# A change to a kernel

A Trainium2 kernel in Tile. Each change is traced through the code before it is run; then its result is given, and at the end why.

## The reference

~~~python
import numpy as np
def setup_inputs():
    B, S, D = (16, 2048, 1024)
    return {'x': np.random.randn(B, S, D).astype(np.float32), 'w': np.random.randn(D, D).astype(np.float32), 'decay': (0.9 * np.random.rand(D) + 0.05).astype(np.float32)}
def reference(x, w, decay):
    B, S, D = x.shape
    xw = x @ w
    out = np.zeros_like(xw)
    out[:, 0, :] = xw[:, 0, :].copy()
    for t in range(1, S):
        out[:, t, :] = decay[None, :] * out[:, t - 1, :] + xw[:, t, :]
    return out.astype(np.float32)
import numpy as _np_drawn
_drawn = setup_inputs
def setup_inputs():
    _np_drawn.random.seed(47498954)
    return _drawn()
~~~

## The kernel

This version passes the check below.

~~~python
import dataclasses
from contextlib import ExitStack
import concourse.bass as bass
import concourse.tile as tile
from concourse import mybir
from concourse._compat import with_exitstack
from concourse.masks import make_identity
FP32 = mybir.dt.float32
BF16 = mybir.dt.bfloat16
ALU = mybir.AluOpType
def _ap(ap_obj: bass.AP, new_ap, extra_offset=0):
    return dataclasses.replace(
        ap_obj,
        ap=[list(p) for p in new_ap],
        offset=ap_obj.offset + extra_offset,
    )
@with_exitstack
def kernel_body(
    ctx: ExitStack,
    tc: tile.TileContext,
    x: bass.AP,
    w: bass.AP,
    decay: bass.AP,
    out: bass.AP,
):
    nc = tc.nc
    pin = tc.keep_in_program_order
    B, S, D = x.shape
    assert w.shape == (D, D)
    NQ = 4
    P = 32
    CQ = D // NQ
    K = CQ // P
    M = K // 2
    TL = 512
    NJ = TL // P
    NC = S // TL
    R = K // 2
    CH = D // 2
    CR = CH // NQ
    const = ctx.enter_context(tc.tile_pool(name="const", bufs=1))
    sb = ctx.enter_context(tc.tile_pool(name="sb", bufs=1))
    psp = ctx.enter_context(tc.tile_pool(name="psp", bufs=1, space=bass.MemoryType.PSUM))
    turns = {}
    def ring(pool, name, count, shape, dtype=FP32):
        i = turns[name] = turns.get(name, -1) + 1
        return pool.tile(shape, dtype, name=f"{name}{i % count}")
    def quad(q):
        return slice(q * P, (q + 1) * P)
    chunks = [(b, c * TL) for b in range(B) for c in range(NC)]
    nch = len(chunks)
    groups = [[c, c + 1] for c in range(0, nch, 2)]
    for g in groups:
        assert chunks[g[0]][0] == chunks[g[1]][0]
    dec = const.tile([128, K], FP32, name="dec")
    dec2 = psp.tile([128, 512], FP32, name="dec2")
    wsb = const.tile([128, K, K, NQ, P], BF16, name="wsb")
    wcols = wsb.rearrange("p k (h r) q i -> p k h q r i", h=2)
    def ot_tile(nj):
        return ring(sb, "ot", 4, [128, nj, CR])
    xb_of = {}
    xw_of = {}
    xt_of = {}
    def load(c, q, j0=0, j1=NJ):
        b, t0 = chunks[c]
        if c not in xb_of:
            xb_of[c] = ring(sb, "xb", 3, [128, NJ, CQ], BF16)
        pin(nc.gpsimd.dma_start(
            out=xb_of[c][quad(q), j0:j1],
            in_=_ap(x, [[D, P], [P * D, j1 - j0], [1, CQ]],
                    (b * S + t0 + j0 * P) * D + q * CQ)))
    def turn(c, j0=0, j1=NJ):
        if c not in xw_of:
            xw_of[c] = ring(sb, "xw", 2, [128, M, NJ, P, 2], BF16)
        src = xb_of[c][:, j0:j1].rearrange("p j c -> p (j c)").bitcast(FP32)
        dst = xw_of[c].rearrange("p m j i e -> p (m j i e)").bitcast(FP32)
        pin(nc.vector.transpose(
            out=dst.rearrange("p (m j i) -> p j m i", m=M, i=P)[:, j0:j1],
            in_=src.rearrange("p (j m c) -> p j m c", m=M, c=P)))
    def part(c, copy, m0, m1, j0=0, j1=NJ):
        if c not in xt_of:
            xt_of[c] = ring(sb, "xt", 5, [128, M, 2, TL], BF16)
        src = xw_of[c][:, m0:m1, j0:j1].rearrange("p m j i e -> p m e (j i)")
        pin(copy(out=xt_of[c][:, m0:m1, :, j0 * P:j1 * P], in_=src))
    def matmul(ps, n, k, xt, t0=0, t1=TL, start=0):
        pin(nc.tensor.matmul(
            out=ps[:, t0:t1],
            lhsT=wsb[:, k, n].rearrange("p q i -> p (q i)"),
            rhs=xt[:, k // 2, k % 2, t0:t1],
            start=(k == 0 and t0 == start),
            stop=(k == K - 1),
        ))
    last = {}
    class Tile:
        def __init__(self, g, n, ps, ot):
            self.b, self.t0 = chunks[g[0]]
            self.T = TL * len(g)
            self.n, self.ps, self.ot = n, ps, ot
            self.final = g == [nch - 1]
            if len(g) == 2:
                self.paired = n % R != R - 1
            else:
                self.paired = n % 2 == 0 and not (self.final and n == K - 2)
            self.so = ring(sb, "so", 4, [128, 2 * TL + 2])
            self.prev = None if self.t0 == 0 else last[n]
            if self.t0 + self.T < S:
                last[n] = const.tile([128, 1], FP32, name=f"keep{n}", bufs=2)
                self.keep = last[n]
            else:
                self.keep = None
        def decayed(self, src):
            h = ring(sb, "h", 4, [128, TL])[:, 0:self.T // 2]
            pin(nc.scalar.activation(
                out=h, in_=src, func=mybir.ActivationFunctionType.Copy,
                scale=dec[:, self.n:self.n + 1]))
            return h
        def pair(self):
            if not self.paired:
                return
            T = self.T
            self.xs = ring(sb, "xs", 3, [128, 2 * TL])[:, 0:T]
            pin(nc.scalar.copy(out=self.xs, in_=self.ps))
            g = self.decayed(self.ps[:, 0:T:2])
            if self.prev is None:
                pin(nc.gpsimd.memset(self.so[:, 1:2], 0.0))
            else:
                pin(nc.scalar.copy(out=self.so[:, 1:2], in_=self.prev))
            pin(nc.gpsimd.tensor_tensor(
                out=self.xs[:, 1:T:2], in0=g, in1=self.xs[:, 1:T:2], op=ALU.add))
        def scan(self):
            T, n, so = self.T, self.n, self.so
            if self.paired:
                pin(nc.vector.tensor_tensor_scan(
                    out=so[:, 3:T + 2:2],
                    data0=dec2[:, n:n + 1].to_broadcast([128, T // 2]),
                    data1=self.xs[:, 1:T:2],
                    initial=0.0 if self.prev is None else self.prev,
                    op0=ALU.mult,
                    op1=ALU.add,
                ))
            else:
                parts = self.ps if isinstance(self.ps, tuple) else (self.ps,)
                size = T // len(parts)
                before = 0.0 if self.prev is None else self.prev
                for i, ps in enumerate(parts):
                    t = 2 + i * size
                    pin(nc.vector.tensor_tensor_scan(
                        out=so[:, t:t + size],
                        data0=dec[:, n:n + 1].to_broadcast([128, size]),
                        data1=ps,
                        initial=before,
                        op0=ALU.mult,
                        op1=ALU.add,
                    ))
                    before = so[:, t + size - 1:t + size]
        def complete(self):
            T, so = self.T, self.so
            if self.paired:
                h = self.decayed(so[:, 1:T + 1:2])
                pin(nc.gpsimd.tensor_tensor(
                    out=so[:, 2:T + 2:2], in0=h, in1=self.xs[:, 0:T:2], op=ALU.add))
            if self.keep is not None:
                pin(nc.scalar.copy(out=self.keep, in_=so[:, T + 1:T + 2]))
        def back(self):
            T, n = self.T, self.n
            pin(nc.vector.transpose(
                out=self.ot[:, :, n % R * P:(n % R + 1) * P],
                in_=self.so[:, 2:T + 2].rearrange("p (i t) -> p i t", t=P)))
            if self.final:
                if n % 2:
                    self.store(n - 1, n + 1)
            elif n % R == R - 1:
                self.store(n + 1 - R, n + 1)
        def store(self, n0, n1):
            c0 = n0 % R * P
            size = (n1 - n0) * P
            for q in (0, 2, 1, 3):
                pin(nc.sync.dma_start(
                    out=_ap(out, [[D, P], [P * D, self.T // P], [1, size]],
                            (self.b * S + self.t0) * D + n0 // R * CH + q * CR + c0),
                    in_=self.ot[quad(q), :, c0:c0 + size]))
    room = [ot_tile(2 * NJ).rearrange("p j c -> p (j c)") for _ in range(2)]
    size = M * CH
    stage = {(0, 0): room[0][:, 0:size],
             (0, 1): room[0][:, size:size * 3 // 2].bitcast(BF16),
             (1, 0): room[1][:, 0:size // 2].bitcast(BF16),
             (1, 1): room[1][:, size // 2:size].bitcast(BF16)}
    def load_w(queue, h, e):
        for q in range(NQ):
            pin(queue.dma_start(
                out=stage[h, e][quad(q)].rearrange("p (m d) -> p m d", m=M),
                in_=_ap(w, [[2 * D, P], [2 * P * D, M], [1, CH]],
                        (q * CQ + e) * D + h * CH)))
    def settle(h, e, m, copy):
        src = stage[h, e][:, m * CH:(m + 1) * CH]
        pin(copy(out=wcols[:, 2 * m + e, h],
                 in_=src.rearrange("p (q r i) -> p q r i", q=NQ, r=R)))
    idle = const.tile([128, TL], BF16, name="idle")
    spare = ring(psp, "spare", 1, [128, TL])
    rows = const.tile([128, 2, P], FP32, name="rows")
    pin(nc.vector.memset(idle, 0.0))
    pin(nc.vector.memset(rows, 0.0))
    for _ in range(34):
        pin(nc.tensor.matmul(out=spare, lhsT=idle[:, 0:128], rhs=idle, start=True, stop=True))
    H = NJ // 2
    halves = ((0, H), (H, NJ))
    load_w(nc.sync, 0, 0)
    for q in range(NQ):
        pin(nc.sync.dma_start(
            out=rows[q * P:q * P + R],
            in_=_ap(decay, [[P, R], [CH, 2], [1, P]], q * CR)))
    for j0, j1 in halves:
        for q in range(NQ):
            load(0, q, j0, j1)
    load_w(nc.gpsimd, 0, 1)
    for j0, j1 in halves:
        for q in range(NQ):
            load(1, q, j0, j1)
    load_w(nc.gpsimd, 1, 0)
    load_w(nc.gpsimd, 1, 1)
    for q in range(NQ):
        load(2, q)
    def enter(c, j0, j1):
        turn(c, j0, j1)
        part(c, nc.vector.tensor_copy, 0, 2, j0, j1)
        part(c, nc.scalar.copy, 2, M, j0, j1)
    for e in range(2):
        for m in range(M):
            settle(0, e, m, nc.vector.tensor_copy if m < M // 2 else nc.scalar.copy)
        if e == 0:
            for j0, j1 in halves:
                enter(0, j0, j1)
    cols = const.tile([128, 2, P], FP32, name="cols")
    pin(nc.vector.transpose(out=cols, in_=rows))
    pin(nc.vector.tensor_copy(
        out=dec.rearrange("p (h r) -> p h r", h=2), in_=cols[:, :, 0:R]))
    pin(nc.vector.tensor_tensor(out=dec2[:, 0:K], in0=dec, in1=dec, op=ALU.mult))
    for j0, j1 in halves:
        enter(1, j0, j1)
    for m in range(M):
        settle(1, 0, m, nc.vector.tensor_copy)
    agenda = {}
    loads = []
    def at(step, f, *args):
        agenda.setdefault(step, []).append(lambda: f(*args))
    def turn_and_load(c):
        turn(c)
        if 2 <= c < nch - 3:
            loads.extend((c + 3, q) for q in range(NQ))
    for m in range(M):
        at(0, settle, 1, 1, m, nc.vector.tensor_copy)
    steps = {2: (3, 3, 4), 3: (4, 5, 5), 4: (7, 8, 10)}
    for gi, g in enumerate(groups):
        for l, c in enumerate(g):
            if c > 1:
                ahead = (-7, -6, -4) if l else (-11, -10, -8)
                when = steps.get(c, [gi * K + s for s in ahead])
                at(when[0], turn_and_load, c)
                at(when[1], part, c, nc.scalar.copy, 0, 2)
                at(when[2], part, c, nc.scalar.copy, 2, M)
    waiting = []
    def behind(new):
        if new is not None:
            new.pair()
        before = waiting[-1] if waiting else None
        if before is not None and before.paired:
            before.scan()
        if new is not None and not new.paired:
            new.scan()
        if before is not None:
            before.complete()
        waiting.append(new)
        if len(waiting) == 4:
            waiting.pop(0)
        for tl, lag in ((waiting[0] if len(waiting) == 3 else None, True),
                        (before, False)):
            if tl is not None and tl.paired == lag:
                tl.back()
    loads.extend((c, q) for c in (3, 4) for q in range(NQ))
    slots = [(g, n) for g in groups[:-1] for n in range(K)]
    slots += [(groups[-1], n) for n in range(R)]
    slots += [([c], n) for c in groups[-1] for n in range(R, K)]
    for step, (g, n) in enumerate(slots):
        T = TL * len(g)
        if n % R == 0:
            ot = ot_tile(NJ * len(g))
        if step == 0:
            heads = [ring(psp, "ps", 3, [128, T]) for _ in range(3)]
            firsts = [ps[:, 0:TL] for ps in heads] + [spare]
            for j0, j1 in halves:
                for k in range(0, K, 2):
                    for i in range(R):
                        matmul(firsts[i], i, k, xt_of[0], j0 * P, j1 * P)
            for k in range(1, K, 2):
                for i in range(R):
                    matmul(firsts[i], i, k, xt_of[0])
            for j0, j1 in halves:
                for i in range(2):
                    for k in range(K):
                        matmul(heads[i][:, TL:T], i, k, xt_of[1], j0 * P, j1 * P, j0 * P)
        if step < R:
            if n < 3:
                ps, second = heads[n], heads[n][:, TL:T]
            else:
                second = ring(psp, "ps", 3, [128, TL])
                ps = (spare, second)
            if n >= 2:
                for k in range(K):
                    matmul(second, n, k, xt_of[1])
        else:
            if len(g) == 2 or n % R < 3:
                ps = ring(psp, "ps", 3, [128, T])
            else:
                ps = ring(psp, "spare", 1, [128, TL])
            for k in range(K):
                for l, c in enumerate(g):
                    matmul(ps[:, l * TL:(l + 1) * TL], n, k, xt_of[c])
        behind(Tile(g, n, ps, ot))
        for f in agenda.pop(step, []):
            f()
        for _ in range(2 if len(loads) > NQ else 1):
            if loads:
                load(*loads.pop(0))
    behind(None)
    behind(None)
    assert not agenda and not loads
_INS = ['x', 'w', 'decay']
_OUTS = [((16, 2048, 1024), 'float32')]
def kernel(**inputs):
    import numpy as _np
    import concourse.bacc as _bacc
    import concourse.tile as _tile
    from concourse import mybir as _mybir
    from concourse.bass_utils import run_bass_kernel_spmd as _run
    nc = _bacc.Bacc("TRN2", target_bir_lowering=False, num_devices=1)
    arrays, args = {}, []
    for name in _INS:
        a = _np.ascontiguousarray(inputs[name])
        if a.dtype.kind in "iu":
            a = a.astype(_np.int64)
        arrays[f"in_{name}_dram"] = a
        args.append(nc.dram_tensor(f"in_{name}_dram", a.shape, _mybir.dt.from_np(a.dtype), kind="ExternalInput").ap())
    for i, (shape, dtype) in enumerate(_OUTS):
        dt = _mybir.dt.from_np(_np.dtype(dtype))
        args.append(nc.dram_tensor(f"out_{i}_dram", shape, dt, kind="ExternalOutput").ap())
    with _tile.TileContext(nc) as tc:
        kernel_body(tc, *args)
    r = _run(nc, [arrays], core_ids=[0])
    got = tuple(r.results[0][f"out_{i}_dram"] for i in range(len(_OUTS)))
    return got[0]
~~~

## The check

Each version is built for the chip and then run in the instruction-level simulator with its race detector on. The run must end, and the outputs must be finite and agree with the reference within bounds. A version can fail by a data race, a semaphore race, a deadlock, NaN or inf, wrong values, a read of memory that it has not written, or a refusal by the build. The simulator fills memory that was never written with NaN and refuses most reads of bytes that still belong to an earlier tile. Tile gives a tile its slot at its first write; tiles of one tag take their slots in the order in which the code first writes them, while other ready work may be reordered; a deadlock over slots is found when the kernel is built. The race detector takes semaphore waits and drains, with what follows from them, as order. Queue order serves between TensorE's matmuls and transposes, except in the row-tile case below; on another engine it does not order a compute instruction's write after an earlier compute instruction's read, whatever the distance. It also counts as data races, when nothing orders them, two engines on one PSUM bank and 32-partition quadrant, reads included; two matmuls from different row tiles of one tiling mode into one bank and quadrant; and two Pool instructions in which different Q7 cores both read or both write the same 16 partitions, the cores being counted from each operand's start partition. A wait on an engine's compute instruction covers its earlier compute instructions. Most reads of SBUF or PSUM bytes last written under another tensor's name are refused, padding included.

## Change 1, to the kernel above

~~~diff
--- before.py
+++ after.py
@@ -92,15 +92,14 @@
         ))
     last = {}
     class Tile:
-        def __init__(self, g, n, ps, ot):
+        def __init__(self, g, n, ps, ot, there):
             self.b, self.t0 = chunks[g[0]]
             self.T = TL * len(g)
-            self.n, self.ps, self.ot = n, ps, ot
+            self.n, self.ps, self.ot, self.there = n, ps, ot, there
             self.final = g == [nch - 1]
-            if len(g) == 2:
-                self.paired = n % R != R - 1
-            else:
-                self.paired = n % 2 == 0 and not (self.final and n == K - 2)
+            self.paired = n % R != R - 1
+            if len(tiles) in flips or len(tiles) - len(slots) in flips:
+                self.paired = not self.paired
             self.so = ring(sb, "so", 4, [128, 2 * TL + 2])
             self.prev = None if self.t0 == 0 else last[n]
             if self.t0 + self.T < S:
@@ -166,11 +165,11 @@
             pin(nc.vector.transpose(
                 out=self.ot[:, :, n % R * P:(n % R + 1) * P],
                 in_=self.so[:, 2:T + 2].rearrange("p (i t) -> p i t", t=P)))
-            if self.final:
-                if n % 2:
-                    self.store(n - 1, n + 1)
-            elif n % R == R - 1:
-                self.store(n + 1 - R, n + 1)
+            self.there.add(n)
+            size = 2 if self.final and n >= R else R
+            n0 = n // size * size
+            if self.there.issuperset(range(n0, n0 + size)):
+                self.store(n0, n0 + size)
         def store(self, n0, n1):
             c0 = n0 % R * P
             size = (n1 - n0) * P
@@ -181,18 +180,20 @@
                     in_=self.ot[quad(q), :, c0:c0 + size]))
     room = [ot_tile(2 * NJ).rearrange("p j c -> p (j c)") for _ in range(2)]
     size = M * CH
-    stage = {(0, 0): room[0][:, 0:size],
-             (0, 1): room[0][:, size:size * 3 // 2].bitcast(BF16),
-             (1, 0): room[1][:, 0:size // 2].bitcast(BF16),
-             (1, 1): room[1][:, size // 2:size].bitcast(BF16)}
-    def load_w(queue, h, e):
+    stage = {(0, 0, 0): room[0][:, 0:size // 2],
+             (0, 0, M // 2): room[0][:, size // 2:size * 3 // 4].bitcast(BF16),
+             (0, 1, 0): room[0][:, size:size * 3 // 2].bitcast(BF16),
+             (1, 0, 0): room[1][:, 0:size // 2].bitcast(BF16),
+             (1, 1, 0): room[1][:, size // 2:size].bitcast(BF16)}
+    def load_w(queue, h, e, m0=0, m1=M):
         for q in range(NQ):
             pin(queue.dma_start(
-                out=stage[h, e][quad(q)].rearrange("p (m d) -> p m d", m=M),
-                in_=_ap(w, [[2 * D, P], [2 * P * D, M], [1, CH]],
-                        (q * CQ + e) * D + h * CH)))
+                out=stage[h, e, m0][quad(q)].rearrange("p (m d) -> p m d", m=m1 - m0),
+                in_=_ap(w, [[2 * D, P], [2 * P * D, m1 - m0], [1, CH]],
+                        (q * CQ + m0 * 2 * P + e) * D + h * CH)))
     def settle(h, e, m, copy):
-        src = stage[h, e][:, m * CH:(m + 1) * CH]
+        m0 = M // 2 if (h, e) == (0, 0) and m >= M // 2 else 0
+        src = stage[h, e, m0][:, (m - m0) * CH:(m - m0 + 1) * CH]
         pin(copy(out=wcols[:, 2 * m + e, h],
                  in_=src.rearrange("p (q r i) -> p q r i", q=NQ, r=R)))
     idle = const.tile([128, TL], BF16, name="idle")
@@ -204,86 +205,117 @@
         pin(nc.tensor.matmul(out=spare, lhsT=idle[:, 0:128], rhs=idle, start=True, stop=True))
     H = NJ // 2
     halves = ((0, H), (H, NJ))
-    load_w(nc.sync, 0, 0)
+    load_w(nc.sync, 0, 0, 0, M // 2)
     for q in range(NQ):
         pin(nc.sync.dma_start(
             out=rows[q * P:q * P + R],
             in_=_ap(decay, [[P, R], [CH, 2], [1, P]], q * CR)))
-    for j0, j1 in halves:
+    cols = const.tile([128, 2, P], FP32, name="cols")
+    def load_half(i):
         for q in range(NQ):
-            load(0, q, j0, j1)
-    load_w(nc.gpsimd, 0, 1)
-    for j0, j1 in halves:
-        for q in range(NQ):
-            load(1, q, j0, j1)
-    load_w(nc.gpsimd, 1, 0)
-    load_w(nc.gpsimd, 1, 1)
-    for q in range(NQ):
-        load(2, q)
-    def enter(c, j0, j1):
-        turn(c, j0, j1)
-        part(c, nc.vector.tensor_copy, 0, 2, j0, j1)
-        part(c, nc.scalar.copy, 2, M, j0, j1)
-    for e in range(2):
-        for m in range(M):
-            settle(0, e, m, nc.vector.tensor_copy if m < M // 2 else nc.scalar.copy)
-        if e == 0:
-            for j0, j1 in halves:
-                enter(0, j0, j1)
-    cols = const.tile([128, 2, P], FP32, name="cols")
-    pin(nc.vector.transpose(out=cols, in_=rows))
-    pin(nc.vector.tensor_copy(
-        out=dec.rearrange("p (h r) -> p h r", h=2), in_=cols[:, :, 0:R]))
-    pin(nc.vector.tensor_tensor(out=dec2[:, 0:K], in0=dec, in1=dec, op=ALU.mult))
-    for j0, j1 in halves:
-        enter(1, j0, j1)
-    for m in range(M):
-        settle(1, 0, m, nc.vector.tensor_copy)
-    agenda = {}
-    loads = []
-    def at(step, f, *args):
-        agenda.setdefault(step, []).append(lambda: f(*args))
+            load(i // 2, q, *halves[i % 2])
+    def load_part(i):
+        load_w(nc.gpsimd, *((0, 0, M // 2, M), (0, 1), (1, 0), (1, 1))[i])
+    def settle_one(i, copy):
+        settle(i // 8, i // 4 % 2, i % 4, copy)
+    def decays(i):
+        pin(nc.vector.transpose(out=cols, in_=rows))
+        pin(nc.vector.tensor_copy(
+            out=dec.rearrange("p (h r) -> p h r", h=2), in_=cols[:, :, 0:R]))
+        pin(nc.vector.tensor_tensor(out=dec2[:, 0:K], in0=dec, in1=dec, op=ALU.mult))
+    slots = [(g, n) for g in groups[:-1] for n in range(K)]
+    slots += [([c], n) for c in groups[-1] for n in range(K)]
+    tiles = []
     def turn_and_load(c):
         turn(c)
         if 2 <= c < nch - 3:
             loads.extend((c + 3, q) for q in range(NQ))
-    for m in range(M):
-        at(0, settle, 1, 1, m, nc.vector.tensor_copy)
-    steps = {2: (3, 3, 4), 3: (4, 5, 5), 4: (7, 8, 10)}
-    for gi, g in enumerate(groups):
-        for l, c in enumerate(g):
-            if c > 1:
-                ahead = (-7, -6, -4) if l else (-11, -10, -8)
-                when = steps.get(c, [gi * K + s for s in ahead])
-                at(when[0], turn_and_load, c)
-                at(when[1], part, c, nc.scalar.copy, 0, 2)
-                at(when[2], part, c, nc.scalar.copy, 2, M)
-    waiting = []
-    def behind(new):
-        if new is not None:
-            new.pair()
-        before = waiting[-1] if waiting else None
-        if before is not None and before.paired:
-            before.scan()
-        if new is not None and not new.paired:
-            new.scan()
-        if before is not None:
-            before.complete()
-        waiting.append(new)
-        if len(waiting) == 4:
-            waiting.pop(0)
-        for tl, lag in ((waiting[0] if len(waiting) == 3 else None, True),
-                        (before, False)):
-            if tl is not None and tl.paired == lag:
-                tl.back()
-    loads.extend((c, q) for c in (3, 4) for q in range(NQ))
-    slots = [(g, n) for g in groups[:-1] for n in range(K)]
-    slots += [(groups[-1], n) for n in range(R)]
-    slots += [([c], n) for c in groups[-1] for n in range(R, K)]
+    loads = [(c, q) for c in (2, 3, 4) for q in range(NQ)]
+    deeds = {
+        "P": lambda s: tiles[s % len(slots)].pair(),
+        "S": lambda s: tiles[s % len(slots)].scan(),
+        "C": lambda s: tiles[s % len(slots)].complete(),
+        "B": lambda s: tiles[s % len(slots)].back(),
+        "T": turn_and_load,
+        "X": lambda c: part(c, nc.scalar.copy, 0, 2),
+        "Y": lambda c: part(c, nc.scalar.copy, 2, M),
+        "x": lambda c: part(c, nc.vector.tensor_copy, 0, 2),
+        "y": lambda c: part(c, nc.vector.tensor_copy, 2, M),
+        "W": lambda i: settle_one(i, nc.vector.tensor_copy),
+        "w": lambda i: settle_one(i, nc.scalar.copy),
+        "M": load_half,
+        "U": load_part,
+        "E": lambda i: turn(i // 2, *halves[i % 2]),
+        "F": lambda i: part(i // 2, nc.vector.tensor_copy, 0, 2, *halves[i % 2]),
+        "G": lambda i: part(i // 2, nc.scalar.copy, 2, M, *halves[i % 2]),
+        "f": lambda i: part(i // 2, nc.vector.tensor_copy, 2, M, *halves[i % 2]),
+        "D": decays,
+        "L": lambda i: load(*loads.pop(0)) if loads else None,
+    }
+    agenda = {
+        -99: "M0 M1 U0 U1 M2 M3 U2 U3 L L L W0 w1 E0 F0 G0 w3 W2 E1 F1 G1 W4 w5 W6 w7 E2 F2 D G2 E3 F3 G3 W8 W9 W10 W11",
+        0: "w12 L L w13 P0 S0",
+        1: "w14 L P1 L",
+        2: "S1 W15 P2 B0 S2",
+        3: "T2 L S3 C0 C1 C2",
+        4: "L P4 X2 L Y2 L B2 T3 B1 L",
+        5: "P5 C3 X3 L S4",
+        6: "B3 L Y3 S5 L P6 C5 C4 T4",
+        7: "S7 S6 X4 L C7 C6 B5 B4 B7",
+        8: "",
+        9: "P8 B6 S8 P9 L L T5 C8",
+        10: "P10 L L S9 L C9 L B8",
+        11: "X5 S10 L C10 S11 B9",
+        12: "P12 L B11 B10 C11 Y4",
+        13: "P13 S12 T6 Y5 C12 L",
+        14: "S13 P14 C13 L B12 L L",
+        15: "S15 X6 S14 C14 B13",
+        16: "L P16 B14 B15 Y6 L L",
+        -16: "P-16 B-17 S-16 C-16 C-17",
+        -15: "P-15",
+        -14: "S-15 B-18 B-16 P-14",
+        -13: "P-13 S-14 S-13 B-15",
+        -12: "P-12",
+        -11: "B-13 C-15 P-11 S-12 C-13 S-11 C-14 C-12",
+        -10: "P-10 B-14 C-11",
+        -9: "P-9 S-9 B-12",
+        -8: "S-10 P-8 S-8 B-11",
+        -7: "C-10 C-8 C-9 P-7 B-9",
+        -6: "P-6 B-10 S-7 C-7 B-8",
+        -5: "P-5 S-6 S-5",
+        -4: "C-6 B-7 B-5 P-4 B-6",
+        -3: "P-3 S-4 S-3",
+        -2: "P-2 S-2 C-4 C-3 B-4",
+        -1: "B-3 P-1 S-1 B-2 C-5 B-1 C-1 C-2",
+    }
+    flips = (0, 1, -2, -15, -8)
+    later = {10: ["Y4"]}
+    for c in range(5, nch):
+        first = c // 2 * K
+        ahead = (7, 6, 4) if c % 2 else (11, 10, 8)
+        for letter, a in zip("TXY", ahead):
+            later.setdefault(first - a, []).append(f"{letter}{c}")
+    def usual(s):
+        paired = [t.paired for t in tiles]
+        do = [f"P{s}"] if paired[s] else []
+        if paired[s - 1]:
+            do.append(f"S{s - 1}")
+        if not paired[s]:
+            do.append(f"S{s}")
+        do.append(f"C{s - 1}")
+        if paired[s - 2]:
+            do.append(f"B{s - 2}")
+        if not paired[s - 1]:
+            do.append(f"B{s - 1}")
+        return do + later.get(s, []) + ["L"] * (2 if len(loads) > NQ else 1)
+    def perform(do):
+        for deed in do:
+            deeds[deed[0]](int(deed[1:] or 0))
+    perform(agenda[-99].split())
     for step, (g, n) in enumerate(slots):
         T = TL * len(g)
         if n % R == 0:
-            ot = ot_tile(NJ * len(g))
+            ot, there = ot_tile(NJ * len(g)), set()
         if step == 0:
             heads = [ring(psp, "ps", 3, [128, T]) for _ in range(3)]
             firsts = [ps[:, 0:TL] for ps in heads] + [spare]
@@ -295,7 +327,7 @@
                 for i in range(R):
                     matmul(firsts[i], i, k, xt_of[0])
             for j0, j1 in halves:
-                for i in range(2):
+                for i in range(3):
                     for k in range(K):
                         matmul(heads[i][:, TL:T], i, k, xt_of[1], j0 * P, j1 * P, j0 * P)
         if step < R:
@@ -304,7 +336,7 @@
             else:
                 second = ring(psp, "ps", 3, [128, TL])
                 ps = (spare, second)
-            if n >= 2:
+            if n >= 3:
                 for k in range(K):
                     matmul(second, n, k, xt_of[1])
         else:
@@ -315,15 +347,11 @@
             for k in range(K):
                 for l, c in enumerate(g):
                     matmul(ps[:, l * TL:(l + 1) * TL], n, k, xt_of[c])
-        behind(Tile(g, n, ps, ot))
-        for f in agenda.pop(step, []):
-            f()
-        for _ in range(2 if len(loads) > NQ else 1):
-            if loads:
-                load(*loads.pop(0))
-    behind(None)
-    behind(None)
-    assert not agenda and not loads
+        tiles.append(Tile(g, n, ps, ot, there))
+        left = step - len(slots)
+        do = agenda.get(step, agenda.get(left) if left >= -2 * K else None)
+        perform(usual(step) if do is None else do.split())
+    assert not loads
 _INS = ['x', 'w', 'decay']
 _OUTS = [((16, 2048, 1024), 'float32')]
 def kernel(**inputs):
~~~

### Trace

1. The hunks in order.
   - `Tile` takes `there`. `paired` becomes `n % R != R - 1`, toggled by `flips` on the step number.
   - `back` stores once `there` covers a range of columns.
   - `stage`, `load_w` and `settle` split block (0,0) in two: fp32 on sync, bf16 on gpsimd.
   - The prologue, `behind` and the old agenda become the string agenda with `deeds`, `later` and `usual`.
   - The last group runs as two single chunks, so there are 31·8+16 = 264 slots.
   - `heads[2]` gets its second bank at step 0.
   - Tags touched: so(4), xs(3), h(4), ps(3), spare, ot(4), xb(3), xw(2), xt(5), keep(2).

2. Staging. M=4, CH=512, and `room` holds 4096 fp32.
   - (0,0,0) is fp32 0:1024, two m of 512.
   - (0,0,2) is words 1024:1536, which is 1024 bf16, again two m.
   - (0,1,0) is words 2048:3072, which is 2048 bf16.
   - The pieces are disjoint. The source offset `m0 * 2 * P` is 128 rows, which matches m=2 at stride 64.
   - `settle` indexes `m - m0`. The casting loads go out on gpsimd, where the Trainium skill puts DMA casts.

3. Are the weights ready? `settle_one(i)` gives h=i//8, e=i//4%2, m=i%4. The -99 list settles 0 to 11. 12 and 13 come at step 0, 14 at step 1, 15 at step 2. Steps 0–3 need only 0–7, and step 4 is the first to need h=1. `D` precedes S0, so `dec` and `dec2` are written in time.

4. PSUM. `heads[2][:, TL:T]` is a separate bank. Each half issues k=0 with start. The second start clears bits of the whole bank, but by the Trainium skill's PSUM page the data stay, and the first half's sum is already complete. Chunk 1's parts (E2 F2 G2 E3 F3 G3) precede these matmuls. Banks remain 3·2+1+1 = 8.

5. ps reuse.
   - Step 3 takes ps0 after S0; step 4 takes ps1 after S1 (step 2); step 5 takes ps2 after P2; step 6 takes ps0 after S3; step 10 takes ps1 after S7; step 11 takes ps2 after P8 (step 9).
   - In the tail the steps -13, -9, -5 and -1 use spare, each read by its own S in that step.
   - Step -11 reuses the buffer of -15, read by S-15 at -14. Every consumer precedes the reuse.

6. Pairing. Steps 0 and 1 are unpaired by the flip, 2 is paired and 3 is unpaired, so the tuple `(spare, second)` meets the scan branch. In the tail -15, -13, -9, -8, -5, -2 and -1 are unpaired. `len(tiles)` equals the step, because construction precedes `append`. A P on an unpaired tile returns at once.

7. Order inside each tile.
   - Tile 2: P2, S2 at step 2, C2 at 3, B2 at 4. Tile 6: P6, S6, C6, then B6 at 9.
   - C15 is absent. Tile 15 is unpaired and ends its batch, so `keep` is None and that call would do nothing.
   - Step 17 takes over with P17, S16, C16, and B14 and B15 are already done.
   - Step 247 ends with S246, S247, C246, B245. The agenda then supplies B-17, C-17 and B-18.
   - Tail: -12 runs P at -12, S and C at -11, B at -9; -10 runs P, S at -8, C at -7, B at -6; -3 runs P and S at -3, C at -2, B at -1. None is missing, and no needed order is reversed.

8. keep. The keeps of chunk 62 are written by C-16 (step -16), C-15, C-14, C-13 and C-12 (-11), C-11 (-10), C-10 and C-9 (-7). Two buffers per n suffice.

9. xs, in order of paired P calls. The sequence starts 2,4,5,6, so P6 reuses tile 2's after C2 (step 3). P8 follows C4, P10 follows C6 and P16 follows C12. In the tail P-11 follows C-16, P-10 follows C-14, P-7 follows C-12, P-4 follows C-10 and P-3 follows C-7. Each release is earlier in the code.

10. so, slot s%4. P4 comes after B0 and C0, P5 after B1, P6 after B2, S7 after B3. In the tail P-14 follows B-18 within step -14, and P-11 follows C-15 within step -11. S-8 follows B-12, P-3 follows B-7 and S-2 follows B-6. Two places differ: `-10: "P-10 B-14 C-11"` and `-6: "P-6 B-10 S-7 C-7 B-8"`.

11. Does P-10 deadlock? Tile 254 uses so2, and so does tile 250.
   - P-10's scalar copy into `so[:, 1:2]` is the first write, and it waits for B-14, a Vector transpose written later.
   - B-14 needs C-14, whose scalar `decayed` and Pool add stand at step -11, before P-10 on both queues.
   - Vector instructions ahead of B-14 (S-12, S-11) need P-12 and P-11, also earlier.
   - No edge leads from B-14 back to P-10, so per-engine order has no cycle.
   - P-6 behind B-10 is alike: S-10 is at -8 and C-10 at -7.
   - The body of `keep_in_program_order` is not printed. A single order across engines would turn this into a deadlock; per-engine order would not.

12. Loads and turns, xb ring of 3.
   - (3,0) is loaded at step 0 after E0 and E1. Chunk 2 is complete at step 0, before T2 at 3. (3,3) lands at step 3, before T3 at 4. (4,0) follows E2 and E3.
   - (4,3) is popped at the end of step 4, so T4 at 6 is safe. (5,0) is popped after T2. (5,3) is popped at 7, before T5 at 9. (6,3) at 10 precedes T6 at 13. (7,3) at 13 precedes T7 at 17.
   - Step 17 starts with two entries, (9,2) and (9,3). Afterwards one load per step matches one T per four steps.
   - T60 (step 229) pushes the last, chunk 63, drained well before T63 at 241, so `assert not loads` holds.

13. xw and xt. T4 comes after Y2, T5 after Y3 (step 6), T6 at 13 after Y4 at 12, T7 after Y5. X5 at 11 overwrites chunk 0's xt, last used at step 7. X6 at 15 overwrites chunk 1's. Chunks 62 and 63 have T, X, Y at 237/238/240 and 241/242/244, all under `usual`.

14. Stores. For size R the set fills on the fourth back only. For the final n≥4, B-3 completes {4,5} and the later of B-2 and B-1 completes {6,7}. Each column block is stored once. ot slots return four halves later, after their stores.

15. Same-engine reuse, for example S-8 after B-12 on Vector, goes through a tile release. Tile generates the semaphores for those, and the toggles add no new kind of access.

16. Weighing. Order, values and coverage all close. The riskiest access is P-10's first write of so2 ahead of B-14 (with P-6 ahead of B-10). It is closed by C-14 standing at step -11 and by B-14 sitting on another engine with no dependence on P-10. The forecast is a pass, with a build-time slot deadlock as the main alternative.

Verdict before the run: it passes the check (chance of passing: 77 in 100).

### Result

The version passed the check. It also gave the right result on a Trainium2 chip.

## Why change 1 passed

A near version produced NaN or inf:

~~~text
output 0 (16, 2048, 1024): relative error nan (under 2e-2 is asked for); farthest at (15, 1536, 512): nan for 18.356725692749023; 131072 of 33554432 elements are not finite
~~~

From that version to this one (the hunks that bear on the fault; 6 others are left out):

~~~diff
--- before.py
+++ after.py
@@ -98,7 +98,7 @@
             self.n, self.ps, self.ot, self.there = n, ps, ot, there
             self.final = g == [nch - 1]
-            self.paired = n % R != R - 1 and not (self.final and n == K - 2)
-            if len(tiles) in direct or len(tiles) - len(slots) in direct:
-                self.paired = False
+            self.paired = n % R != R - 1
+            if len(tiles) in flips or len(tiles) - len(slots) in flips:
+                self.paired = not self.paired
             self.so = ring(sb, "so", 4, [128, 2 * TL + 2])
             self.prev = None if self.t0 == 0 else last[n]
@@ -167,5 +167,5 @@
                 in_=self.so[:, 2:T + 2].rearrange("p (i t) -> p i t", t=P)))
             self.there.add(n)
-            size = 2 if self.final else R
+            size = 2 if self.final and n >= R else R
             n0 = n // size * size
             if self.there.issuperset(range(n0, n0 + size)):
@@ -261,21 +242,52 @@
         "x": lambda c: part(c, nc.vector.tensor_copy, 0, 2),
         "y": lambda c: part(c, nc.vector.tensor_copy, 2, M),
-        "W": lambda m: settle(1, 1, m, nc.vector.tensor_copy),
-        "w": lambda m: settle(1, 1, m, nc.scalar.copy),
+        "W": lambda i: settle_one(i, nc.vector.tensor_copy),
+        "w": lambda i: settle_one(i, nc.scalar.copy),
+        "M": load_half,
+        "U": load_part,
+        "E": lambda i: turn(i // 2, *halves[i % 2]),
+        "F": lambda i: part(i // 2, nc.vector.tensor_copy, 0, 2, *halves[i % 2]),
+        "G": lambda i: part(i // 2, nc.scalar.copy, 2, M, *halves[i % 2]),
+        "f": lambda i: part(i // 2, nc.vector.tensor_copy, 2, M, *halves[i % 2]),
+        "D": decays,
         "L": lambda i: load(*loads.pop(0)) if loads else None,
     }
     agenda = {
-        0: "P0 W0 W1 W2 W3 L L",
-        1: "P1 S0 L L",
-        2: "P2 S1 C0 L L",
-        3: "S2 S3 C1 C2 B0 B1 B3 L L",
-        4: "P4 C3 T2 X2 Y2 B2 L",
-        5: "P5 S4 C4 T3 X3 L",
-        6: "P6 S5 C5 Y3 B4 L",
-        7: "S6 S7 C6 B5 L",
-        8: "P8 C7 T4 X4 B6 B7 L",
-        -1: "S-1 C-2 B-2 C-1 B-1",
+        -99: "M0 M1 U0 U1 M2 M3 U2 U3 L L L W0 w1 E0 F0 G0 w3 W2 E1 F1 G1 W4 w5 W6 w7 E2 F2 D G2 E3 F3 G3 W8 W9 W10 W11",
+        0: "w12 L L w13 P0 S0",
+        1: "w14 L P1 L",
+        2: "S1 W15 P2 B0 S2",
+        3: "T2 L S3 C0 C1 C2",
+        4: "L P4 X2 L Y2 L B2 T3 B1 L",
+        5: "P5 C3 X3 L S4",
+        6: "B3 L Y3 S5 L P6 C5 C4 T4",
+        7: "S7 S6 X4 L C7 C6 B5 B4 B7",
+        8: "",
+        9: "P8 B6 S8 P9 L L T5 C8",
+        10: "P10 L L S9 L C9 L B8",
+        11: "X5 S10 L C10 S11 B9",
+        12: "P12 L B11 B10 C11 Y4",
+        13: "P13 S12 T6 Y5 C12 L",
+        14: "S13 P14 C13 L B12 L L",
+        15: "S15 X6 S14 C14 B13",
+        16: "L P16 B14 B15 Y6 L L",
+        -16: "P-16 B-17 S-16 C-16 C-17",
+        -15: "P-15",
+        -14: "S-15 B-18 B-16 P-14",
+        -13: "P-13 S-14 S-13 B-15",
+        -12: "P-12",
+        -11: "B-13 C-15 P-11 S-12 C-13 S-11 C-14 C-12",
+        -10: "P-10 B-14 C-11",
+        -9: "P-9 S-9 B-12",
+        -8: "S-10 P-8 S-8 B-11",
+        -7: "C-10 C-8 C-9 P-7 B-9",
+        -6: "P-6 B-10 S-7 C-7 B-8",
+        -5: "P-5 S-6 S-5",
+        -4: "C-6 B-7 B-5 P-4 B-6",
+        -3: "P-3 S-4 S-3",
+        -2: "P-2 S-2 C-4 C-3 B-4",
+        -1: "B-3 P-1 S-1 B-2 C-5 B-1 C-1 C-2",
     }
-    direct = ()
+    flips = (0, 1, -2, -15, -8)
     later = {10: ["Y4"]}
     for c in range(5, nch):
~~~

The first 17 and the last 16 steps are now hand-written, so the easiest break is a tile whose `B` never runs. Nothing else writes its columns of `ot` or completes its set, and the columns of that set are then never stored.

The near version shows this. At step -2 its `usual` gives S-3, S-2, C-3 and B-4. B-3 waits one more step, because tile -3 (n=5) is paired. Step -1 was then overridden by `-1: "S-1 C-2 B-2 C-1 B-1"`, which has no B-3. With `size = 2 if self.final else R`, the set held 4 without 5, so `store(4, 6)` never ran.

The message fits. Two n of 128 columns over 512 rows are 131072 elements, and (15, 1536, 512) is the first element of n=4 in the last chunk. By the check's stated rule, output memory that was never written holds NaN.

Here `-1: "B-3 P-1 S-1 B-2 C-5 B-1 C-1 C-2"` begins with B-3, after B-4 at step -2. It fills {4, 5} and starts the store. B-2 and B-1 then fill {6, 7}. The deciding rule comes from the code: `back` is the only caller of `store`.

The trace in hindsight. Step 14, with step 7, decided it: "B-3 completes {4,5}", and no needed S, C or B is missing.

Step 12 is false twice. "(7,3) at 13": counting every `L`, (7,3) is popped at step 12, and step 13 takes (8,0). "Step 17 starts with two entries, (9,2) and (9,3)": step 16 pops (9,0), (9,1) and (9,2), so only (9,3) is left. Both errors are harmless, since every load still precedes its turn.

Step 11 rested on the unprinted body of `keep_in_program_order`. The pass shows that P-10 before B-14 and P-6 before B-10 build without a deadlock.

To carry over. When a hand-written list replaces a generated schedule for some steps, check that every tile's deferred deeds, above all the `back` that triggers a store, appear once across the seam between the two.
